# A change to a kernel

A Trainium2 kernel in raw Bass. Each change is traced through the code before it is run; then its result is given, and at the end why.

## The inputs

From the reference program:

~~~python
D_MODEL = 1024
BATCH = 1
SEQ = 512
DEPTH = 1
D_CONV = D_MODEL // 2
CONV_WIDTH = 31
M_INNER = D_MODEL // 2
M_HEADS = 4
M_HEAD_DIM = M_INNER // M_HEADS
QK_CONV_WIDTH = 4
CHUNK = 64
N_GROUPS = 4
E_PER_GROUP = 8
N_EXPERTS = N_GROUPS * E_PER_GROUP
TOP_K = 2
D_EXPERT = D_MODEL // 2
EXPERT_ROWS = 128
RMS_EPS = 1e-6
LN_EPS = 1e-5
IN_WIDTHS = (D_CONV, D_CONV, M_INNER, M_INNER, M_INNER, M_INNER, M_HEADS, M_HEADS, D_MODEL, D_MODEL)
D_IN = 2 * D_CONV + 4 * M_INNER + 2 * M_HEADS + 2 * D_MODEL
DEPTH_2 = 2
N_A_LAYERS = DEPTH_2 // 2
N_B_LAYERS = DEPTH_2 - N_A_LAYERS
A_HEADS = 8
A_DK = 128
A_DV = 128
A_CONV = 4
A_CHUNK = 64
A_QK = A_HEADS * A_DK
A_V = A_HEADS * A_DV
A_IN = 2 * A_QK + 2 * A_V + 2 * A_HEADS
B_HEADS = 16
B_KV_HEADS = 4
B_GROUP = B_HEADS // B_KV_HEADS
B_DH = 64
B_WINDOW = 128
B_BLOCK = 128
FFN_DIM = 2816
FFN_CONV = 3
EPS = 1e-6
_drawn_inputs = setup_inputs
def setup_inputs(seed=0):
    out = dict(first_inputs(seed))
    for name, value in second_inputs(seed + 1).items():
        if name != "x":
            out[name + "_2"] = value
    return out
def setup_inputs(seed=0):
    import zlib
    import numpy as np
    out = dict(_drawn_inputs(seed))
    spreads = {}
    factors = {'g_norm1': 6.671,
     'conv_dw_b': 5.256,
     'conv_ln_g': 8.0,
     'conv_ln_b': 6.669,
     'qk_conv_b': 7.338,
     'm_norm_g': 8.0,
     'g_norm2': 3.239,
     'b_rg': 8.0,
     'b_re': 8.0,
     'kv_norm_2': 3.631,
     'kv_b_2': 3.668,
     'b_norm_2': 6.147,
     'b_b_q_2': 8.0,
     'b_b_o_2': 9.834,
     'f_conv_b_2': 2.992,
     'b_sinks_2': 7.7}
    for name, (base, spread) in spreads.items():
        noise = np.random.default_rng([zlib.crc32(name.encode()), seed]).standard_normal(out[name].shape)
        drawn = base * np.exp(spread * noise) if base else spread * noise
        out[name] = __import__('jax').numpy.asarray(drawn.astype(out[name].dtype))
    for name, factor in factors.items():
        out[name] = (out[name] * factor).astype(out[name].dtype)
    return out
~~~

## The kernel

This version passes the check below. Parts that the changes do not touch are left out, as marked.

~~~python
from contextlib import ExitStack
import numpy as np
import concourse.bass as bass
from concourse import mybir
ALU = mybir.AluOpType
ACT = mybir.ActivationFunctionType
AX = mybir.AxisListType.X
F32 = mybir.dt.float32
F32R = mybir.dt.float32r
I32 = mybir.dt.int32
P = 128
D = 1024
# ... lines 13 to 55 left out
CONSTS = [("ident", P), ("ones", P), ("after", P), ("tri_strict", P), ("tri_incl", P),
# ... lines 57 to 105 left out
def build(nc, xt_in, wada, wall, wexp, w_if, w_router, w_ab, vecs, rows, b_if, cst_in, ints, att_bias, out_t):
# ... lines 107 to 110 left out
    with ctx:
        def sb(name, shape, dt=F32):
            return ctx.enter_context(nc.sbuf_tensor(name, shape, dt))
# ... lines 114 to 118 left out
        PS = ctx.enter_context(nc.psum_tensor("PS", [P, 8, 512], F32))
# ... lines 120 to 154 left out
        ident, ones = C("ident"), C("ones")
# ... lines 156 to 164 left out
        both = sb("both", [P, NG + E])
# ... lines 166 to 185 left out
        rs = [carve(NT) for _ in range(14)]
        r4 = [carve(NT, NG) for _ in range(3)]
        r8 = [carve(NT, EPG) for _ in range(5)]
        asg = [carve(NT, E) for _ in range(6)]
        onehot = [carve(NT, PAIR_ROWS) for _ in range(FIXED)]
        key = [carve(NT, 2) for _ in range(FIXED)]
# ... lines 192 to 194 left out
        er = [carve(E) for _ in range(10)]
# ... lines 196 to 199 left out
        posi = sb("posi", [P, 2, NT], I32)
# ... lines 201 to 327 left out
        def _(sp):
# ... lines 329 to 400 left out
                rwait(sp, S("m_pc"), done + m_done(-2, 1))
                gates(0, first)
                rwait(sp, S("m_pc"), done + m_done(-2, 3))
                up_second(before[1])
                up_first(0, first[0])
                rwait(sp, S("m_pc"), done + m_done(-2, 5))
                downs(before)
                rwait(sp, S("m_pc"), done + m_done(-1, 1))
                gates(1, second)
                rwait(sp, S("m_pc"), done + m_done(-1, 3))
                up_second(first[1])
                rwait(sp, S("m_pc"), done + m_done(-1, 5))
                downs(first)
                up_first(1, second[0])
            with sp.Fori(AHEAD, n) as d:
                done = 2 * PRODUCTS * d
                before, first, second = experts(2 * d - 1), experts(2 * d), experts(2 * d + 1)
                rwait(sp, S("m_pc"), done + m_done(-2, 3))
                up_second(before[1])
                rwait(sp, S("m_pc"), done + m_done(-2, 5))
                downs(before)
                gates(0, first)
                up_first(0, first[0])
                rwait(sp, S("m_pc"), done + m_done(-1, 3))
                up_second(first[1])
                rwait(sp, S("m_pc"), done + m_done(-1, 5))
                downs(first)
                gates(1, second)
                up_first(1, second[0])
            last = experts(2 * m + 1)
            rwait(sp, S("m_pc"), 2 * PRODUCTS * m + m_done(0, 3))
            up_second(last[1])
            rwait(sp, S("m_pc"), 2 * PRODUCTS * m + m_done(0, 5))
            downs(last)
            rwait(sp, S("m_sg"), 8 * n)
            for q in range(2):
                rwait(sp, S(f"xg{q}"), rows_in_at(None, n))
            sp.dma_start(wab[:], w_ab).then_inc(S("small2"), 16)
            for u in range(NU1, NU1 + 2):
                sp.dma_start(ring[:, u % 2], wall[u]).then_inc(S(f"unit{u % 2}"), 16)
            rwait(sp, S("sc0"), 32 * n + 16 * NT)
            sp.wait_ge(S("sc1"), 16 * (RESTS + NT))
            rwait(sp, S("m_pc"), 2 * PRODUCTS * n)
            for t in range(NT):
                sp.dma_start(A[:, 4 * t:4 * t + 4, :], y_asg.rearrange("(t p c) d -> t p (c d)", p=P, c=2)[t]).then_inc(S(f"to_A{t}"), 16)
            def load(u):
                if UNITS[u] in ("a_in7", "a_out0"):
                    sp.wait_ge(S("mm"), UNIT_USED[UNITS[u - 1]])
                    slot = 0
                else:
                    sp.wait_ge(S("mm"), UNIT_USED[UNITS[u - 2]])
                    slot = u % 2
                sp.dma_start(ring[:, slot], wall[u]).then_inc(S(f"unit{u % 2}"), 16)
            def load_up(layer):
                u0 = UIDX[f"up{layer}_0"]
                load(u0)
                load(u0 + 1)
                with sp.Fori(0, (FU - 3) // 2) as i:
                    for j in range(2):
                        sp.wait_ge(S("mm"), 8 * i + UNIT_USED[UNITS[u0 + j]])
                        sp.dma_start(ring[:, (u0 + j) % 2], wall[bass.ds(2 * i + u0 + 2 + j, 1)].rearrange("a p k n -> p (a k) n")).then_inc(S(f"unit{(u0 + j) % 2}"), 16)
                load(u0 + FU - 1)
            for u in range(NU1 + 2, UIDX["up0_0"]):
                if u == UIDX["a_out1"]:
                    sp.wait_ge(S("d_sm"), 2 * (NT - 1))
                load(u)
            load_up(0)
            for u in range(UIDX["down0_0"], UIDX["w_q1"] + 1):
                load(u)
            sp.wait_ge(S("xt"), 40)
            sp.dma_start(A[:, 12:20, :], att_bias.rearrange("p a b -> p (a b)").rearrange("p (a b) -> p a b", b=512)).then_inc(S("bias"), 16)
            for u in range(UIDX["w_q1"] + 1, UIDX["up1_0"]):
                load(u)
            load_up(1)
            for u in range(UIDX["down1_0"], NU):
                load(u)
            for q in range(NT):
                sp.wait_ge(S("h"), KD + q + 1)
                sp.dma_start(out_t[q], out_rows[:, q]).then_inc(S("out"), 16)
            sp.wait_ge(S("out"), 16 * NT)
# ... lines 481 to 486 stand in the diff
                freed(pe, g - 2)
                w = ring[:, unit_slot(name)]
                for j in range(4):
                    for k in range(k_tiles):
                        last = mm(PS[:, 4 * (g % 2) + j, :], w[:, k0 + k, j * P:(j + 1) * P], rhs(k), start=k == 0, stop=k == k_tiles - 1)
                    last.then_inc(S("mm"), 1)
            def wait_h(n):
                pe.wait_ge(S("h"), KD * (n + 1))
            def norm(n, bank):
                for k in range(KD):
                    pe.wait_ge(S("sq"), sq_count(n) + k + 1)
                    mm(PS[:, bank, :], ones, sq[:, k % 2, :], start=k == 0, stop=k == KD - 1).then_inc(S("sq_used"), 1)
            def norm_quarters(n):
                for k in range(KD):
                    g = QUARTER * (k % 4)
                    pe.wait_ge(S("sq"), sq_count(n) + k + 1)
                    last = mm(PS[g:g + QUARTER, NORM_BANK[n], :], ones[:, 0:QUARTER], A[:, k, :], start=k < 4, stop=k >= 4)
                last.then_inc(S("sq_used"), 1)
            def norm_total(n):
                pe.wait_ge(S("sq"), sq_count(n + 1))
                mm(PS[:, NORM_BANK[n], :], ones, sq[:, 0, :], start=True, stop=True).then_inc(S("sq_used"), 1)
            pe.wait_ge(S("small"), 32)
            norm(0, 0)
            def ada_rows(a):
                pe.wait_ge(S(ada_sem(a)), 16 * (1 if a < 4 else a // 2))
                w = ada_place(a)
                if 2 <= a < 6:
                    pe.wait_ge(S("ada_ev"), a - 1)
                for k in range(KD):
                    g = QUARTER * (k % 4)
                    last = mm(PS[g:g + QUARTER, ada_bank(a), :], sil_rows[:, k, :], w[:, k, :], start=k < 4, stop=k >= 4)
                last.then_inc(S("ada_row"), 1)
            def ada_cols(a, bank):
                if a < 6:
                    pe.wait_ge(S("ada_ev"), a + 1)
                else:
                    pe.wait_ge(S("ada_used"), a - 5)
                for j in range(4):
                    last = mm(PS[:, bank, 4 * a + j:4 * a + j + 1], ada_sums(a)[:, j * P:(j + 1) * P], ones[:, 0:1], start=True, stop=True)
                last.then_inc(S("ada_sum"), 1)
# ... lines 527 to 533 stand in the diff
                return mm(out, w[1], x_[0], start=False, stop=last_)
            def wait_split(n):
                pe.wait_ge(S("h_lo"), KD * (n + 1 + (MIX_SETS if n else 0)))
            for k in range(KD):
                pe.wait_ge(S("h_lo"), k + 1)
                last = product(PS[0:64, 4, :], (wif_hi[:, k, :], wif_lo[:, k, :]), (x_r[:, k, :], h_r[:, k, :]), k == 0, k == KD - 1)
            last.then_inc(S("if_mm"), 1)
            ada_rows(4)
            def v_rows():
                pe.wait_ge(S("ev_act"), 36)
                for t in range(NT):
                    for hd in range(MH):
                        last = nc.tensor.transpose(PS[:, t, hd * P:(hd + 1) * P], A[:, 16 + hd, t * P:(t + 1) * P], ident)
                last.then_inc(S("gT_mm"), 1)
            def conv_mean():
                pe.wait_ge(S("ev_act"), 38)
                pe.wait_ge(S("cv"), CT)
                for i in range(CT):
                    last = mm(PS[:, 0, :], ones, A[:, 40 + i, :], start=i == 0, stop=i == CT - 1)
                last.then_inc(S("cl_mm"), 1)
            def conv_var():
                for i in range(CT):
                    pe.wait_ge(S("cl_sq"), i + 1)
                    last = mm(PS[:, 3, :], ones, A[:, 4 + i, :], start=i == 0, stop=i == CT - 1)
                last.then_inc(S("cl_mm"), 1)
            def gate_columns():
                pe.wait_ge(S("g_rows"), 1)
                for t in range(NT):
                    last = nc.tensor.transpose(PS[:, 2, 256 + 4 * t:260 + 4 * t], gr[5][:, t * P:(t + 1) * P], ident[0:4, 0:4])
                last.then_inc(S("gT_mm"), 1)
            for g in range(10):
                if g == 1:
                    pe.wait_ge(S("if_ev"), 2)
                freed(pe, g - 2)
                for j in range(4):
                    p = 4 * g + j
                    if (g, j) in MOD_AT:
                        pe.wait_ge(S("mod_ev"), 2 + MOD_AT.index((g, j)))
                    pe.wait_ge(S("w_lo"), p + 1)
                    for k in range(KD):
                        last = product(PS[:, 4 * (g % 2) + j, :], (in_hi(p)[:, k, :], ring_r[:, g % 2, k, j * P:(j + 1) * P]),
                                       (x_r[:, k, :], h_r[:, k, :]), k == 0, k == KD - 1)
                    last.then_inc(S("mm"), 1)
                    if j < 2 and g in (0, 2, 4, 8):
                        n = (0, 2, 4, 8).index(g)
                        ada_cols(4 + 2 * n + j, MOD_BANK[n])
                    if p == 0:
                        ada_rows(5)
                    if p == 36:
                        v_rows()
                    if p == 37:
                        conv_mean()
                        gate_columns()
                    if p == 38:
                        conv_var()
            pe.wait_ge(S("g_rows"), 2)
            pe.wait_ge(S("em"), 3)
            pe.wait_ge(S("gT_ev"), 1)
            def head_maxima(hd):
                mm(PS[:, 4, :], max_of[:, hd * P:(hd + 1) * P], max_rows, start=True, stop=True).then_inc(S("ml_s"), 1)
            def head_scores(hd):
                pe.wait_ge(S("qk"), 2 * hd + 2)
                for s in range(NT):
                    mm(score_place(s), A[:, 48 + hd, s * P:(s + 1) * P], A[:, 44 + hd, s * P:T], start=True, stop=True).then_inc(S("ml_s"), 1)
            pe.wait_ge(S("ev_act"), 39)
            head_maxima(0)
            head_scores(0)
            pe.wait_ge(S("ev_act"), 41)
            for hd in range(MH):
                if hd == 1:
                    pe.wait_ge(S("cl_ev"), 1)
                if hd >= 2:
                    pe.wait_ge(S("ml_ad"), hd - 1)
                for s in range(NT):
                    pe.wait_ge(S("ml_p"), NT * hd + s + 1)
                    if s == NT - 1 and hd + 1 < MH:
                        head_maxima(hd + 1)
                    mm(PS[:, num_bank(hd), s * P:T], A[:, 16 + s, hd * P:(hd + 1) * P], A[:, 52 + s, s * P:T], start=s == 0,
                       stop=s == NT - 1)
                    last = mm(PS[:, 7, s * P:T], sums_of[:, hd * P:(hd + 1) * P], A[:, 52 + s, s * P:T], start=not hd and not s,
# ... lines 614 to 616 left out
                    head_scores(hd + 1)
            mm(PS[:, 5, :], group_of, gr[7], start=True, stop=True).then_inc(S("ml_n"), 1)
            def inverse_rows():
                pe.wait_ge(S("ml_h"), 1)
                for hd in range(MH):
                    mm(PS[:, 4 + hd, :], inverse_of[:, hd * P:(hd + 1) * P], inverse_hi, start=True, stop=False)
                    mm(PS[:, 4 + hd, :], inverse_of[:, hd * P:(hd + 1) * P], inverse_lo, start=False, stop=True).then_inc(S("ml_n"), 1)
            def head_means():
                for hd in range(MH):
                    pe.wait_ge(S("ml_h"), 1 + hd + 1)
                    mm(PS[:, 4 + hd, :], ones, A[:, 8 + hd, :], start=True, stop=True).then_inc(S("ml_mu"), 1)
            def head_vars():
                for hd in range(MH):
                    pe.wait_ge(S("ml_sq"), hd + 1)
                    mm(PS[:, 4 + hd, :], ones, A[:, 12 + hd, :], start=True, stop=True).then_inc(S("ml_var"), 1)
            def out_tile_of(q, u_hi, u_lo):
                slot, ks, cols = out_piece(q)
                pe.wait_ge(S("w_lo"), PIECES_IN + q + 1)
                w_lo = ring_r[:, slot, ks, cols]
                for k in range(CT):
                    last = product(PS[:, mix_bank(q), :], (out_hi(q)[:, k, :], w_lo[:, k, :]), (u_hi(k), u_lo(k)), k == 0, k == CT - 1)
                last.then_inc(S("mm"), 1)
            pe.wait_ge(S("h_lo"), KD + CT)
            for q in range(8):
                if q == 2:
                    inverse_rows()
                    head_means()
                if q == 3:
                    head_vars()
                if q >= 4:
                    pe.wait_ge(S("ev_dve"), q - 3)
                out_tile_of(q, lambda k: h_r[:, k, :], lambda k: h_hi_r[:, 2 + k, :])
            pe.wait_ge(S("ml_std"), MH)
            pe.wait_ge(S("h_lo"), 2 * KD)
            for q in range(8, 16):
                if q >= 12:
                    pe.wait_ge(S("ev_dve"), q - 7)
                out_tile_of(q, lambda k: hid_r[:, 16 + k, :], lambda k: hid_r[:, 8 + k, :])
            def router_logits(ks):
                for k in ks:
                    pe.wait_ge(S("xt"), k + 1)
                    last = mm(PS[HALF * (k % 2):HALF * (k % 2 + 1), 4, :], wg[:, k, :], x[:, k, :], start=k < 2, stop=k >= KD - 2)
                return last
            def square_sums(ks):
                for k in ks:
                    g = QUARTER * (k % 4)
                    pe.wait_ge(S("sq"), sq_count(1) + k + 1)
                    last = mm(PS[g:g + QUARTER, 5, :], ones[:, 0:QUARTER], x2[k], start=k < 4, stop=k >= 4)
                return last
            for p in range(KD):
                if p == KD - 1:
                    pe.wait_ge(S("wg"), 5)
                    pe.wait_ge(S("xt"), KD - 2)
                    mm(PS[:, 7, 0:NG + E], ones, wshift[:, 0, 0:NG + E], start=True, stop=True).then_inc(S("logits"), 1)
                    router_logits(range(KD - 2))
                    square_sums(range(4))
                pe.wait_ge(S("ev_dve"), p + 9)
                pe.wait_ge(S("w_lo"), PIECES_IN + 16 + p + 1)
                for k in range(KD):
                    if p == 0:
                        pe.wait_ge(S("h_lo"), 2 * KD + k + 1)
                    last = product(PS[:, mix_bank(16 + p), :], (in_hi(p)[:, k, :], ring_r[:, unit_slot(f"w_out{p // 4}"), k, (p % 4) * P:(p % 4 + 1) * P]),
                                   (merged_hi(k), a_r(24 + k)[:, 0, :]), k == 0, k == KD - 1)
                last.then_inc(S("mm"), 1)
            router_logits(range(KD - 2, KD)).then_inc(S("logits"), 1)
            square_sums(range(4, KD)).then_inc(S("logits"), 1)
            pe.wait_ge(S("eps"), 8)
            pe.wait_ge(S("rexp"), 1)
            for t in range(NT):
                last = mm(PS[:, 6, 64 * t:64 * t + NG + E], lgT[:, t * P:(t + 1) * P], both[:], start=True, stop=True)
            last.then_inc(S("logits"), 1)
            pe.wait_ge(S("rg"), 1)
            for t in range(NT):
                last = mm(PS[:, 7, 64 + t:65 + t], sums_q[:, t * P:(t + 1) * P], ones[:, 0:1], start=True, stop=True)
            last.then_inc(S("logits"), 1)
            def tokens_T(t):
                if t >= 2:
                    pe.wait_ge(S("ht_ev"), t - 1)
                for k in range(KD):
                    last = nc.tensor.transpose(PS[:, 2 * (t % 2) + k // 4, (k % 4) * P:(k % 4 + 1) * P], x[:, k, t * P:(t + 1) * P], ident)
# ... lines 697 to 706 stand in the diff
                    for lo, n, e, bank in ((0, HALF, 0, 5), (HALF, HALF, 1, 5), (P, QUARTER, 0, 4)):
                        v = 4 * (NT * f + t) + 2 * e
                        last = mm(PS[lo % P:lo % P + n, bank + 2 * f, 0:2], onehot[f][:, t, lo:lo + n], C("mine")[:, v:v + 2], start=t == 0, stop=t == NT - 1)
                last.then_inc(S("rank"), 1)
            pe.wait_ge(S("ht_ev"), NT)
            def rows_T(q, count, rest):
                pe.wait_ge(S(f"xg{q}"), count)
                for k in range(KD):
                    last = nc.tensor.transpose(PS[:, k // 4, (k % 4) * P:(k % 4 + 1) * P], xg[q][0][:, k // 4, (k % 4) * P:(k % 4 + 1) * P], ident)
                last.then_inc(S("m_tr"), 1 if rest else 2)
                if not rest:
                    return
                for k in range(KD):
                    last = nc.tensor.transpose(PS[:, 2, k * QUARTER:(k + 1) * QUARTER], xg[q][1][:, k // 4, (k % 4) * P:(k % 4 + 1) * P], ident[QUARTER * q:QUARTER * (q + 1), QUARTER * q:QUARTER * (q + 1)])
                last.then_inc(S("m_tr"), 1)
            def main_of(bank, w, steps):
                for k in range(KD):
                    for j in range(2):
                        last = mm(PS[HALF * j:HALF * (j + 1), bank, :], x_main[:, k // 4, (k % 4) * P + HALF * j:(k % 4) * P + HALF * (j + 1)],
                                  w[j][:, k, :], start=k == 0, stop=k == KD - 1)
                last.then_inc(S("m_pc"), steps)
            def rest_of(w):
                for k in range(KD):
                    for half in range(2):
                        g = HALF * (k % 2) + QUARTER * half
                        last = mm(PS[g:g + QUARTER, 5, 0:256], x_rest[:, k * QUARTER:(k + 1) * QUARTER], w[0][:, k, 256 * half:256 * (half + 1)],
                                  start=k < 2, stop=k >= KD - 2)
                last.then_inc(S("m_pc"), 1)
            def gate_and_up(d, q, rest):
                steps = 1 if rest else 2
                pe.wait_ge(S(f"wg{q}"), 32 * d + 32)
                pe.wait_ge(S("m_x"), 4 * d + (2 * q + 1))
                main_of(3, moe_gate[q], steps)
                if rest:
                    pe.wait_ge(S("m_x"), 4 * d + (2 * q + 2))
                    pe.wait_ge(S("m_y1"), 2 * d + (q + 1))
                    rest_of(moe_gate[q])
                pe.wait_ge(S(f"wu0{q}"), 16 * d + 16)
                pe.wait_ge(S("wu1"), 32 * d + 16 * (q + 1))
                main_of(4, moe_up[q], steps)
                if rest:
                    pe.wait_ge(S("m_h"), 8 * d + (4 * q + 1))
                    rest_of(moe_up[q])
                pe.wait_ge(S("m_h"), 8 * d + (4 * q + 2))
                for k in range(4):
                    last = nc.tensor.transpose(PS[:, 3, k * P:(k + 1) * P], hid_main[:, k * P:(k + 1) * P], ident)
                last.then_inc(S("m_tr"), 1 if rest else 2)
            def rest_T(d, q):
                pe.wait_ge(S("m_h"), 8 * d + (4 * q + 4))
                for k in range(2):
                    last = nc.tensor.transpose(PS[:, 4, k * HALF:(k + 1) * HALF], hid_rest[:, k * P:(k + 1) * P], ident[0:HALF, 0:HALF])
                last.then_inc(S("m_tr"), 1)
            def down(d, q, rest):
                pe.wait_ge(S("m_ht"), 2 * d + (q + 1))
                pe.wait_ge(S("m_y0"), 2 * d + (q + 1))
                for j in range(2):
                    pe.wait_ge(S(f"wd{j}"), 32 * d + 16 * (q + 1))
                for half in range(2):
                    for k in range(4):
                        for j in range(2):
                            last = mm(PS[HALF * j:HALF * (j + 1), 6 + half, :], hT_main[:, k * P + HALF * j:k * P + HALF * (j + 1)],
                                      moe_dn[j][:, 4 * half + k, :], start=k == 0, stop=k == 3)
                last.then_inc(S("m_pc"), 1 if rest else 2)
                if not rest:
                    return
                pe.wait_ge(S("m_hr"), 2 * d + (q + 1))
                for k in range(4):
                    at = HALF * (k % 2) + QUARTER * (k // 2)
                    for t in range(4):
# ... lines 776 to 782 stand in the diff
                rows_T(1 - q, rows_in_at(p + 1), p + 1 < RESTS)
                rest_T(d, q)
                down(d, q, True)
            n = doubles(pe)
            with pe.Fori(RESTS // 2, n) as d:
                for q in range(2):
# ... lines 789 to 794 stand in the diff
                    last = nc.tensor.transpose(PS[:, k, t * P:(t + 1) * P], A[:, 16 + 2 * t + k // 4, (k % 4) * P:(k % 4 + 1) * P], ident)
                    if t == NT - 1:
                        last.then_inc(S("yT"), 1)
            def w_split(slot, k, cols):
                return w_hi_r[:, k, cols], ring_r[:, slot, k, cols]
            def h_split(k):
                return h_hi_r[:, k, :], h_r[:, k, :]
            def hb_split(k):
                return hb_hi_r[:, k, :], top_r[:, k, :]
            def sgroup(g, rhs, frees=False, sums=None, emptied=None):
                name = GROUPS[g][0][0]
                freed(pe, g - 2)
                for j in range(4):
                    pe.wait_ge(S("w_lo"), split_count(UIDX[name], j))
                    if g == G_WQ and j == 3:
                        pe.wait_ge(S("rT"), 1)
                    if emptied is not None:
                        pe.wait_ge(S("l_ev"), emptied + j + 1)
                    for k in range(KD):
                        last = product(PS[:, 4 * (g % 2) + j, :], w_split(unit_slot(name), k, slice(j * P, (j + 1) * P)), rhs(k), k == 0, k == KD - 1)
                        if frees and j == 3 and k < KD - 1:
                            last.then_inc(S("h_free"), 1)
                    last.then_inc(S("mm"), 1)
                    if sums is not None:
                        pe.wait_ge(S("ev_dve"), EMPTIED[g - 1][1] - 4 + j + 1)
                        pe.wait_ge(S("l_sq"), sums + j + 1)
                        mm(PS[:, 4 * ((g + 1) % 2) + j, :], ones, sq[:, (sums + j) % 2, :], start=True, stop=True).then_inc(S("l_mm"), 1)
            def first_tile(g, split, n):
                name = GROUPS[g][0][0]
                freed(pe, g - 2)
                pe.wait_ge(S("w_lo"), split_count(UIDX[name], 0))
                for k in range(KD):
                    pe.wait_ge(S("h_lo"), KD * (split + MIX_SETS) + k + 1)
                    last = product(PS[:, 4 * (g % 2), :], w_split(unit_slot(name), k, slice(0, P)), h_split(k), k == 0, k == KD - 1)
                last.then_inc(S("mm"), 1)
                freed(pe, g - 1)
                norm_quarters(n)
                other_tiles(g, range(1, 2))
                norm_total(n)
            def some_tiles(g, rhs, tiles):
                name = GROUPS[g][0][0]
                for j in tiles:
                    pe.wait_ge(S("w_lo"), split_count(UIDX[name], j))
                    if g == G_WQ and j == 3:
                        pe.wait_ge(S("rT"), 1)
                    for k in range(KD):
                        last = product(PS[:, 4 * (g % 2) + j, :], w_split(unit_slot(name), k, slice(j * P, (j + 1) * P)), rhs(k), k == 0, k == KD - 1)
                    last.then_inc(S("mm"), 1)
            def other_tiles(g, tiles):
                name = GROUPS[g][0][0]
                for j in tiles:
                    pe.wait_ge(S("w_lo"), split_count(UIDX[name], j))
                    for k in range(KD):
                        last = product(PS[:, 4 * (g % 2) + j, :], w_split(unit_slot(name), k, slice(j * P, (j + 1) * P)), h_split(k), k == 0, k == KD - 1)
                    last.then_inc(S("mm"), 1)
            def a_tile(m, ks=range(KD)):
                pe.wait_ge(S("w_lo"), split_count(NU1 + m // 4, m % 4))
                for k in ks:
                    last = product(PS[:, m, :], w_split(unit_slot(UNITS[NU1 + m // 4]), k, slice((m % 4) * P, (m % 4 + 1) * P)), h_split(k), k == 0, k == KD - 1)
                if ks[-1] == KD - 1:
                    last.then_inc(S("mm"), 1)
            FIRST_KS, LAST_KS = range(KD // 2), range(KD // 2, KD)
            for k in range(KD):
                if k == 5:
                    norm_quarters(2)
                if k == 6:
                    norm_total(2)
                pe.wait_ge(S("h_lo"), KD * (1 + MIX_SETS) + k + 1)
                for m in range(min(k + 1, 4)):
                    if k == m:
                        pe.wait_ge(S("w_lo"), split_count(NU1, m))
                    for kk in range(0 if k == m else k, k + 1):
                        last = product(PS[:, m, :], w_split(unit_slot(UNITS[NU1]), kk, slice(m * P, (m + 1) * P)), h_split(kk), kk == 0, kk == KD - 1)
                    if k == KD - 1:
                        last.then_inc(S("mm"), 1)
            def gate_rows(ks):
                for k in ks:
                    last = product(PS[0:2 * DH, 4, :], (wab_hi[:, k, :], wab_lo[:, k, :]), h_split(k), k == 0, k == KD - 1)
                return last
            gate_rows(FIRST_KS)
# ... lines 875 to 881 left out
            for t in range(NT):
                last = nc.tensor.transpose(PS[:, 7, 16 * t:16 * t + 16], ab_rows[:, t * P:(t + 1) * P], ident[0:2 * DH, 0:2 * DH])
# ... lines 884 to 898 left out
            for t in range(NT):
# ... lines 900 to 903 left out
                for hd in range(DH):
                    last = nc.tensor.transpose(PS[:, 4 + 2 * (t % 2) + hd // 4, (hd % 4) * P:(hd % 4 + 1) * P], A[:, 46 + hd, t * P:(t + 1) * P], ident)
# ... lines 906 to 914 left out
            for t in range(NT):
# ... lines 916 to 920 left out
                for hd in range(DH):
                    last = nc.tensor.transpose(PS[:, 2 * (t % 2) + hd // 4, (hd % 4) * P:(hd % 4 + 1) * P], A[:, 8 + hd, t * P:(t + 1) * P], ident)
# ... lines 923 to 981 left out
            def o_transposed(c):
                pe.wait_ge(S("o"), 2 * c + 1)
                for hd in range(DH):
                    last = nc.tensor.transpose(PS[:, 2 * (c % 2) + hd // 4, (hd % 4) * P:(hd % 4 + 1) * P], o_tok[:, hd, :], ident)
# ... lines 986 to 1041 left out
            def ffn(layer, g_up, g_dn, split, n):
# ... lines 1043 to 1056 left out
                for m in range(2):
                    g = g_dn + m
                    freed(pe, g - 2)
                    for ui in range(3):
                        u = UIDX[f"down{layer}_{3 * m + ui}"]
# ... lines 1062 to 1083 left out
            for t in range(NT):
                last = mm(PS[:, 3, t:t + 1], rstd[0:1, t * P:(t + 1) * P], ones[0:1, 0:1], start=True, stop=True)
# ... lines 1086 to 1098 left out
            def weights_T(u):
# ... lines 1100 to 1102 left out
                for i in range(4):
                    for kk in range(0 if u // KVH else 1, 2):
                        n = 2 * i + kk
                        last = nc.tensor.transpose(PS[:, 4 + n // 4, (n % 4) * P:(n % 4 + 1) * P], A[:, p_at(u) + n // 4, (n % 4) * P:(n % 4 + 1) * P], ident)
# ... lines 1107 to 1118 left out
            def rows_out(u):
                pe.wait_ge(S("at_on"), u + 1)
                for i in range(2):
                    last = nc.tensor.transpose(PS[:, 6 + u % 2, 256 + i * P:256 + (i + 1) * P], o_rows(u)[:, i * P:(i + 1) * P], ident)
# ... lines 1123 to 1159 left out
            for q in range(NT):
                mm(PS[:, 4 + q, 0:P], ones, squares[:, 0, q * P:(q + 1) * P], start=True, stop=False)
            for q in range(NT):
                pe.wait_ge(S("sq"), sq_count(7) + KD - 1 + q + 1)
                mm(PS[:, 4 + q, 0:P], ones, squares[:, KD - 1, q * P:(q + 1) * P], start=False, stop=True).then_inc(S("sq_used"), 1)
        @block.scalar
        def _(act):
# ... lines 1167 to 1254 left out
                    act.wait_ge(S("mm"), out_tile(q - 4))
# ... lines 1256 to 1386 left out
                    act.wait_ge(S("mm"), tile_done(u - 1, j) if free_count is None else free_count)
# ... lines 1388 to 1565 left out
            def ffn(layer, g_up):
# ... lines 1567 to 1589 left out
                act.wait_ge(S("mm"), UNIT_USED[f"up{layer}_{FU - 1}"])
                hidden(range(13, FT))
                for u in range(5):
                    for j in range(4):
                        w_hi(UIDX[f"down{layer}_{u}"] + 1, j)
# ... lines 1595 to 1664 left out
        def _(dve):
# ... lines 1666 to 1737 left out
            any_rows = ident[0:SPLIT_ROWS].rearrange("p (a b) -> p a b", a=1).broadcast_to([SPLIT_ROWS, MH, P])
            link(tt(max_rows.rearrange("p (a b) -> p a b", b=P), any_rows, any_rows, ALU.subtract))
            tt(max_of.rearrange("p (a b) -> p a b", b=P), ident[0:SPLIT_ROWS, 0:4].rearrange("p (a b) -> p a b", b=1).broadcast_to([SPLIT_ROWS, MH, P]),
               ident[0:SPLIT_ROWS, 32:36].rearrange("p (a b) -> p a b", b=1).broadcast_to([SPLIT_ROWS, MH, P]), ALU.add)
# ... lines 1742 to 1786 left out
            cp(group_of.rearrange("p (a b) -> p a b", b=QUARTER), ident[0:4, 0:4].rearrange("p (a b) -> p a b", b=1).broadcast_to([4, MH, QUARTER])).then_inc(S("em"), 1)
# ... lines 1788 to 1827 left out
            cp(inverse_of.rearrange("p (a b) -> p a b", b=P), ident.rearrange("p (a b) -> p a b", b=QUARTER)[:, :, 0:1].broadcast_to([P, MH, P]))
# ... lines 1829 to 1846 left out
                dve.wait_ge(S("mm"), out_tile(q))
# ... lines 1848 to 1914 left out
            tt(both[:], ident[:, 0:NG + E], ident[:, HALF:HALF + NG + E], ALU.add).then_inc(S("eps"), 1)
# ... lines 1916 to 2254 left out
            def ffn(layer, g_up, g_dn):
# ... lines 2256 to 2295 left out
                for m in range(2):
                    u = UIDX[f"down{layer}_{3 * m}"]
# ... lines 2298 to 2410 left out
        def _(pool):
# ... lines 2412 to 2498 left out
def pack(I):
# ... lines 2500 to 2502 left out
    def put(name, *slabs):
        o = 0
        for s in slabs:
            wall[UIDX[name], :, o:o + s.shape[1]] = s
            o += s.shape[1]
# ... lines 2508 to 2522 left out
    for l in range(2):
        up, dn = g["f_w_up_2"][l], g["f_w_down_2"][l]
        for i in range(FU):
            u = np.concatenate([slab(up, 0, 8, 256 * i, 256), slab(up, 0, 8, FF + 256 * i, 256)], 2)
            put(f"up{l}_{i}", u)
        for m in range(2):
            for i in range(3):
                put(f"down{l}_{3 * m + i}", slab(dn, 8 * i, 8 if i < 2 else FT - 16, 512 * m))
# ... lines 2531 to 2547 left out
    vecs = np.concatenate([feat(np.ascontiguousarray(src[n])) for n, _ in VECS], 1)
    assert vecs.shape == (P, NVEC)
# ... lines 2550 to 2555 left out
    cst = np.concatenate([np.eye(P), np.ones((P, P)), np.where(f < p, NEG, 0.0), (p < f) * 1.0, (p <= f) * 1.0,
# ... lines 2557 to 2568 left out
def kernel(**inputs):
# ... lines 2570 to 2573 left out
    handles = {name: nc.dram_tensor(name, list(v.shape), mybir.dt.from_np(v.dtype), kind="ExternalInput").ap() for name, v in arrays.items()}
# ... lines 2575 to 2578 left out
~~~

## The check

Each version is built for the chip and then run in the instruction-level simulator with its race detector on. The run must end, and the outputs must be finite and agree with the reference within bounds. A version can fail by a data race, a semaphore race, a deadlock, NaN or inf, wrong values, a read of memory that it has not written, or a refusal by the build. The simulator fills memory that was never written with NaN and refuses most reads of bytes that still belong to an earlier tile.

## Change 1, to the kernel above

~~~diff
--- before.py
+++ after.py
@@ -481,6 +481,9 @@
         @block.tensor
         def _(pe):
             mm = nc.tensor.matmul
+            def spare(out, n):
+                for _ in range(n):
+                    mm(out, ident[:, 0:out.shape[0]], ones, start=True, stop=True)
             def group(g, k_tiles, rhs, k0=0):
                 name = GROUPS[g][0][0]
                 unit_here(pe, name)
@@ -527,7 +530,9 @@
             pe.wait_ge(S("eps"), 7)
             for a in range(4):
                 ada_rows(a)
+                spare(PS[:, 4, 0:P], 2)
                 ada_cols(a, 1)
+            spare(PS[:, 4, 0:P], 10)
             def product(out, w, x_, first, last_):
                 mm(out, w[0], x_[0], start=first, stop=False)
                 mm(out, w[0], x_[1], start=False, stop=False)
@@ -697,10 +702,12 @@
                 last.then_inc(S("ht_mm"), 1)
             for t in range(NT):
                 tokens_T(t)
+            spare(PS[:, 4, 256:256 + P], 8)
             pe.wait_ge(S("asg"), 1)
             every = asg[2].rearrange("p a b -> p (a b)")
             mm(PS[:, 7, 0:NT * E], ones, every, start=True, stop=True)
             mm(PS[:, 6, 0:NT * E], C("tri_strict"), every, start=True, stop=True).then_inc(S("rank"), 1)
+            spare(PS[:, 4, 256:256 + P], 10)
             for f in range(FIXED):
                 pe.wait_ge(S("rg"), 4 + f)
                 for t in range(NT):
@@ -776,7 +783,9 @@
                         last = mm(PS[QUARTER * t:QUARTER * (t + 1), 5, 256:512], hT_rest[:, at:at + QUARTER],
                                   moe_dn[0][:, 4 * (t // 2) + k, 256 * (t % 2):256 * (t % 2 + 1)], start=k == 0, stop=k == 3)
                 last.then_inc(S("m_pc"), 1)
+            spare(PS[:, 4, 256:256 + P], 13)
             rows_T(0, 32, True)
+            spare(PS[:, 4, 256:256 + P], 7)
             for p in range(RESTS):
                 d, q = p // 2, p % 2
                 gate_and_up(d, q, True)
@@ -789,6 +798,7 @@
                     gate_and_up(d, q, False)
                     rows_T(1 - q, rows_in_at(2 * d + (q + 1), d + q), False)
                     down(d, q, False)
+            spare(PS[:, 2, 0:P], 44)
             for t in range(NT):
                 pe.wait_ge(S("y_sum"), t + 1)
                 for k in range(KD):
~~~

### Trace

1. The diff, hunk by hunk.
   - Hunk 1 adds `spare(out, n)`: n fp32 matmuls `ident[:, 0:128]` by `ones`, start and stop True, with no wait and no increment.
   - Hunk 2 writes bank 4, columns 0:128: 2 matmuls for each a in 0..3, then 10 more.
   - Hunk 3 writes bank 4, columns 256:384: 8 after `tokens_T`, 10 after the bank 7/6 count matmuls.
   - Hunk 4 writes bank 4, columns 256:384: 13 before `rows_T(0, 32, True)`, 7 after it.
   - Hunk 5 writes bank 2, columns 0:128: 44 before the final transposes.

2. Operands. Each `out` is [128,128], so `out.shape[0]` is 128; the output fits one bank, 512 bytes of 2 KiB, all four quadrants. `ident` and `ones` are names in CONSTS; `pe.wait_ge(S("small"), 32)` precedes `norm(0, 0)`, which already reads `ones`. The call `transpose(..., ident)` shows `ident` is a usable fp32 operand. No semaphore counts move.

3. Hunk 2: does bank 4 hold anything live? `norm(0, 0)` uses bank 0 and `ada_cols(a, 1)` bank 1. `ada_bank` is left out. `ada_rows(4)` is issued right after the gate product into `PS[0:64, 4, :]`, without waiting for `if_ev`, which only g == 1 waits on; so rows 4 and 5 cannot sensibly use bank 4. For a = 0..3 the printed lines do not state the bank. The product's first matmul restarts bank 4 after the spares, and the Trainium skill's TensorE page states that matmuls complete in program order, so later readers behind `if_mm` see only the product.

4. Hunk 3, first call. Bank 4 last held `router_logits`, in two 64-partition halves. Is that evacuated? The next matmuls read `lgT` against `both`, which sums the two halves, after waits on `eps` 8 and `rexp` 1. `lgT` comes from bank 4, so its read precedes them. `tokens_T` writes banks 0 to 3 only. The 8 spares and the following 10 meet no reader of bank 4, on these lines.

5. Next on the queue comes the FIXED loop. The tuple `(P, QUARTER, 0, 4)` with `bank + 2 * f` gives, for f = 0, partitions 0:32 of bank 4, columns 0:2; (0, 64) and (64, 64) go to bank 5. For f = 1 the banks are 6 and 7. Each f ends with `last.then_inc(S("rank"), 1)`. The first f follows the second spare call, so its start=True restarts the bank bits, and no spare falls inside the accumulation over t = 0..3.

6. Hunk 4: is the rank result in bank 4 read out before the 13 spares? Between the last `rank` increment and the spares, PE meets only `pe.wait_ge(S("ht_ev"), NT)`; function definitions issue nothing. `ht_ev` is the release of token transposes in banks 0 to 3: `tokens_T(t)` waits for `ht_ev` t - 1 before reusing a bank pair. Nothing printed ties it to the rank read, and all token transposes were issued before the rank matmuls. `rg` 4 + f releases `onehot[f]`; for f = 1 it might follow a read of f = 0's result, but separate `onehot` buffers and separate banks per f suggest both are filled without that round trip. The reader's line is left out.

7. What did order the next bank 4 write before? `rows_T` waits `xg0` 32, rows fetched by positions that come out of rank, so the rank read precedes it. The 13 spares stand ahead of that wait. They write columns 256:384, not 0:2, so rank bytes survive. Yet the Trainium skill's PSUM page says two engines on one bank and quadrant collide even at disjoint columns; partitions 0:32 are quadrant 0, which a 128-partition spare covers. The kernel respects this elsewhere: `rest_of`, writing bank 5 columns 0:256, waits `m_y1` for columns 256:512.

8. The 7 later spares follow `xg0` 32, hence the rank read; `main_of(4, ...)` then restarts bank 4. They close.

9. Hunk 5: bank 2 was last written by the rest transposes of `rows_T`, released by `m_x` waits in later `gate_and_up` calls; trips of the `Fori` pass `rest` False and touch banks 0 and 1 only. The final transposes overwrite bank 2 on the same queue. Closed.

10. Weighing: no deadlock, shape fault or wrong accumulation appears. The open place is the 13 spares on bank 4, quadrant 0, with no printed wait on the evacuation of `PS[0:32, 4, 0:2]`. The forecast is a PSUM bank conflict there, with the hidden reader and its relation to `rg` 5 or `ht_ev` as the remaining doubt.

Verdict before the run: it fails with a data race (chance of passing: 36 in 100).

### Result

The version failed with a data race.

~~~text
PsumBankConflict: PSUM bank conflict (core 0): PE WRITE(PS) and the earlier DVE READ(PS) both use PSUM bank 4, partitions 0-31, and nothing orders them: the earlier instruction is DVE instruction #475 and engine PE is only synchronized with DVE instructions through #473.
Prior Instruction I-11747 : DVE TensorTensor out=[dt.int32@idx_set+2:[[8, 32], [1, 2]]] in=[dt.float32@PS_set+2048:[[4096, 32], [1, 2]], dt.float32@cst_set+828:[[862, 32], [1, 2]]] op=AluOpType.add  update:S[posi]++1
Current Instruction I-2659 :  PE Matmult wait:S[ht_ev]>=4 out=[dt.float32@PS_set+2304:[[4096, 128], [1, 128]]] in=[dt.float32@cst_set+128:[[862, 128], [1, 128]], dt.float32@cst_set:[[862, 128], [1, 128]]] start_tensor_calc=True stop_tensor_calc=True tile_size=(128, 128) tile_position=(0, 0) 
~~~

## Trying a fix

Steps 6 and 7 found it: DVE #475, the add into `idx`, reads bank 4, partitions 0-31, while PE, even past its wait for `ht_ev` >= 4, is ordered only through #473. That same wait does release bank 3, so both spare calls around `rows_T(0, 32, True)` can go there without a later wait.

~~~diff
--- before.py
+++ after.py
@@ -784,7 +784,7 @@
                                   moe_dn[0][:, 4 * (t // 2) + k, 256 * (t % 2):256 * (t % 2 + 1)], start=k == 0, stop=k == 3)
                 last.then_inc(S("m_pc"), 1)
-            spare(PS[:, 4, 256:256 + P], 13)
+            spare(PS[:, 3, 0:P], 13)
             rows_T(0, 32, True)
-            spare(PS[:, 4, 256:256 + P], 7)
+            spare(PS[:, 3, 0:P], 7)
             for p in range(RESTS):
                 d, q = p // 2, p % 2
~~~

Bank 3 was last written by `tokens_T(3)`, whose evacuation the wait for `ht_ev` at NT covers. `rows_T` writes banks 0 to 2, and the first `main_of(3, ...)` restarts bank 3 on the same queue, so no value changes and no count moves. The remaining risk is a hidden fault in the 44 spares on bank 2, which the first run never reached; the `m_x` waits of the later `gate_and_up` calls likely release that bank. Chance of passing: 86 in 100.

The patched version passed the check.

The run confirms that both spare calls pass on bank 3; it was not run on a chip. The patch cures the fault and adds no wait: all 20 matmuls keep their places on the PE queue, 13 of them still ahead of the `xg0` wait. Moving the later 7 was likely unneeded, as they follow that wait; no run tested them on bank 4 alone. That `ht_ev` covers bank 3's evacuation rests on left-out lines, inferred from `tokens_T`.

## Why change 1 failed

The deciding rule is in the message and on the Trainium skill's PSUM page: two engines on one bank and quadrant collide even at disjoint columns. Before the change, `rows_T` waited on `xg0` ahead of any later bank 4 write, and the rows it waits for are likely fetched by `idx`, on left-out lines. On a chip an overlap would raise `PSUM_COLLISION` and could corrupt the read; not run there.

The trace in hindsight. The forecast was right, for the right cause: steps 6 and 7 decided it. Step 9 is false where it says trips of the `Fori` "touch banks 0 and 1 only"; their `gate_and_up` and `down` also write banks 3, 4, 6 and 7. Bank 2 is still untouched there, so its conclusion stands. Step 6 rested on the left-out DVE reader, which the message supplied. Step 3 inferred `ada_bank` for rows 4 and 5 and left it open for a = 0..3, and step 4 inferred the `lgT` evacuation, as those lines are left out; the patched version keeps the spares of hunks 2 and 3 unchanged and passes, as it does the 44 spares in bank 2.

To carry over. When matmuls are added into a PSUM bank, find each read or write that another engine makes in that bank and quadrant, whatever its columns, and check that semaphore waits order it before or after the new writes.
